# A change to a kernel

A Trainium2 kernel in raw Bass. Each change is traced through the code before it is run; then its result is given, and at the end why.

## The inputs

From the reference program:

~~~python
D_MODEL = 1024
BATCH = 1
SEQ = 512
DEPTH = 1
DEC_BATCH = 8
DEC_SEQ = 4
PAST_LEN = 1024
PAGE_SIZE = 128
HEAD_DIM = 64
D_RWKV = D_MODEL // 2
D_SB = D_MODEL // 2
H_RWKV = D_RWKV // HEAD_DIM
H_SB = D_SB // HEAD_DIM
N_BRANCH = 2
DECAY_LORA = max(32, int(round(1.8 * D_MODEL ** 0.5 / 32)) * 32)
AAA_LORA = max(32, int(round(1.8 * D_MODEL ** 0.5 / 32)) * 32)
GATE_LORA = max(32, int(round(0.6 * D_MODEL ** 0.8 / 32)) * 32)
D_FF = ((8 * D_MODEL // 3 + 127) // 128) * 128
W_IN_COLS = 3 * D_RWKV + 3 * D_SB + N_BRANCH * D_MODEL
Q_BLOCK = 128
SB_SCALE = HEAD_DIM ** -0.5
SB_BIAS_INIT = -6.0
LN_EPS = 1e-5
LNX_EPS = 64e-5
DN_ALPHA = (2.0 * DEPTH) ** 0.25
DN_BETA = (8.0 * DEPTH) ** -0.25
kernel_name = "rwkv7_stickbreaking_parallel_deepnorm_macaron_step"
~~~

The reference program's inputs, by name, type and shape:

~~~text
x_prompt: float32 [1, 512, 1024]
x_sample: float32 [8, 4, 1024]
cache_k: float32 [1, 80, 128, 8, 64]
cache_v: float32 [1, 80, 128, 8, 64]
state_wkv: float32 [1, 8, 8, 64, 64]
state_shift: float32 [1, 8, 1024]
page_table: int32 [8, 8]
ln1_g: float32 [1, 1024]
ln1_b: float32 [1, 1024]
ffn1_w_in: float32 [1, 1024, 5632]
ffn1_w_out: float32 [1, 2816, 1024]
w_in: float32 [1, 1024, 5120]
mu_rkv: float32 [1, 1536]
mu_wag: float32 [1, 3, 1024]
w0: float32 [1, 512]
w_w1: float32 [1, 1024, 64]
w_w2: float32 [1, 64, 512]
a0: float32 [1, 512]
a_w1: float32 [1, 1024, 64]
a_w2: float32 [1, 64, 512]
g_w1: float32 [1, 1024, 160]
g_w2: float32 [1, 160, 512]
k_k: float32 [1, 512]
k_a: float32 [1, 512]
r_k: float32 [1, 8, 64]
lnx_g: float32 [1, 512]
lnx_b: float32 [1, 512]
sb_bias: float32 [1, 8]
w_branch: float32 [1, 1024, 1024]
w_out: float32 [1, 1024, 1024]
ln2_g: float32 [1, 1024]
ln2_b: float32 [1, 1024]
ffn2_w_in: float32 [1, 1024, 5632]
ffn2_w_out: float32 [1, 2816, 1024]
ln3_g: float32 [1, 1024]
ln3_b: float32 [1, 1024]
~~~

## The kernel

This version passes the check below. Parts that the changes do not touch are left out, as marked.

~~~python
from contextlib import ExitStack
import numpy as np
import concourse.bass as bass
from concourse import mybir
from concourse.alu_op_type import AluOpType as ALU
F32 = mybir.dt.float32
F32R = mybir.dt.float32r
I32 = mybir.dt.int32
ACT = mybir.ActivationFunctionType
AX = mybir.AxisListType
P = 128
D_MODEL = 1024
KT = D_MODEL // P
SEQ = 512
NB = 8
DS = 4
TS = NB * DS
T = SEQ + TS
TX = T + NB
HALF = T // 2
HALFX = TX // 2
D_FF = 2816
FT = D_FF // P
FH = FT // 2
HD = 64
NH = 8
HP = NH // 2
PAGE = 128
N_PAGES = 8
N_PHYS = 80
PAST = PAGE * N_PAGES
CH = 64
LEVELS = 6
NT = SEQ // P
ALPHA = 2.0 ** 0.25
LN_EPS = 1e-5
LNX_EPS = 64e-5
DECAY = -float(np.exp(-0.5))
SCALE = HD ** -0.5
GL = 80
UNIT = 2048
MASKED = -30000.0
VEC = {}
NVEC = 0
# ... lines 45 to 50 left out
CST = {}
NCST = 0
# ... lines 53 to 57 left out
N_MASKS = (4 + LEVELS) * P
# ... lines 59 to 61 left out
    def put(name, a):
        c[:, CST[name]:CST[name] + a.shape[1]] = a
# ... lines 64 to 67 left out
    same = row // CH == col // CH
    put("score", np.concatenate([same & (row < col), same & (row <= col)], 1))
    same = row // DS == col // DS
# ... lines 71 to 82 left out
    seen = (DS - 1 - np.arange(DS)[None]) < row % DS
# ... lines 84 to 86 left out
def build(nc, io):
    ctx = ExitStack()
    with ctx:
        sems = {}
        def S(name):
            name = STEPS[name][0] if name in STEPS else name
            if name not in sems:
                sems[name] = ctx.enter_context(nc.semaphore(name))
            return sems[name]
        STEPS = {}
        def in_a_row(shared, steps, first=0):
            for name, times in steps:
                STEPS[name] = (shared, first, 1)
                first += times
        def in_turn(shared, *steps):
            for j, name in enumerate(steps):
                STEPS[name] = (shared, j + 1 - len(steps), len(steps))
        def step(name, n=1):
            shared, first, every = STEPS[name]
            return S(shared), first + every * n
# ... lines 107 to 121 left out
        ctx.enter_context(nc.sbuf_tensor("arena", [P, arena_bytes // 4], F32))
        class Region:
            def __init__(self, start, size):
                self.start, self.at, self.end = start, start, start + size
            def tensor(self, name, shape, dtype=F32):
                size = 4 * int(np.prod(shape[1:]))
                assert self.at + size <= self.end, (name, self.at + size - self.end)
                t = nc.alloc_sbuf_tensor_at(name, shape, dtype, offset=self.at)
                self.at += (size + 31) // 32 * 32
                return t
        whole = Region(base0, arena_bytes)
        def region(size):
            r = Region(whole.at, size)
            whole.at += size
            assert whole.at <= whole.end
            return r
        keepers = region((4 * (NVEC + P + KT * NB + 2 * TS) + 15 * 32 + 31) // 32 * 32 + 64)
        vecs = keepers.tensor("vecs", [P, NVEC])
        mean_w = keepers.tensor("mean_w", [P, P])
        eps = keepers.tensor("eps", [P, 2])
        spare = keepers.tensor("spare", [P, 1])
        before = keepers.tensor("before", [P, KT, NB])
        one_less = keepers.tensor("one_less", [P, HP])
        self4 = keepers.tensor("self4", [P, DS])
        ends = keepers.tensor("ends", [P, HP, 2])
        own_self = keepers.tensor("own_self", [P, 2, NB, DS])
        page_of = keepers.tensor("page_of", [1, NB * N_PAGES], I32)
        split_at = whole.at
        split_r = region(2 * 4 * KT * TX)
        xh = split_r.tensor("xh", [P, KT, TX], F32R)
# ... lines 152 to 164 left out
        temp_r.at = temp_at
# ... lines 166 to 169 left out
        big_bytes = 2 * 4 * FT * T + 128
        big_r = region(big_bytes)
        gh = big_r.tensor("gh", [P, FT, T], F32R)
        gl = big_r.tensor("gl", [P, FT, T], F32R)
        big_r.at = big_at
        proj = big_r.tensor("proj", [P, 20, TX])
        g_at = big_r.at
        big_r.at += 16 * TX * 4
        vt = big_r.tensor("vt", [P, NT + 1, 512])
        inner2 = big_r.tensor("inner2", [P, 512])
        inner2g = big_r.tensor("inner2g", [GL, 2, 512])
        big_r.at -= 4 * 1536
        ar_late = big_r.tensor("ar_late", [P, HP, 2, P])
        e_ex = big_r.tensor("e_ex", [P, HP, P])
        big_r.at = g_at
        lora = big_r.tensor("lora", [P, 6, TX])
        temp_r.at = temp_at
        temp_diff = temp_r.tensor("temp_diff", [P, 4, T])
        G_BYTES = 16 * TX * 4
        g_r = Region(g_at, G_BYTES)
        a_b = g_r.tensor("a_b", [P, HP, T])
        g_out = g_r.tensor("g_out", [P, HP, T])
# ... lines 192 to 200 left out
        psum = ctx.enter_context(nc.psum_tensor("psum", [P, 8, 512], F32))
        def vec(name, i):
            return vecs[:, VEC[name] + i:VEC[name] + i + 1]
        class Stage:
            def __init__(self, name, n, cols, first):
                self.name, self.n, self.cols, self.m0 = name, n, cols, first // 2
                assert first % 2 == 0 and n % 2 == 0
        stages, at = {}, 0
# ... lines 209 to 213 left out
        MERGE_COLS = [2 * D_MODEL, D_MODEL]
        MID_COLS = [2 * 1024, 2 * 8 * GL, 2 * 8 * GL, 3 * 512, 3 * 512, 2 * 512]
# ... lines 216 to 219 left out
        def load_unit(eng, s, m, src, cols):
            eng.wait_ge(hi_made[s], m + 1)
            eng.wait_ge(lo_made[s], m + 1)
            eng.dma_start(raw[s][:, 0:cols], src).then_inc(landed[s], 16)
        def make_hi(eng, s, m, cols, ready=None):
            if ready is None:
                eng.wait_ge(landed[s], (m + 1) * 16)
            else:
                eng.wait_ge(*ready)
            eng.wait_ge(used[s], m + 1)
            eng.activation(whi[s][:, 0:cols], raw[s][:, 0:cols], ACT.Copy).then_inc(hi_made[s], 1)
        def make_lo(eng, s, m, cols):
            eng.wait_ge(hi_made[s], m + 2)
            eng.tensor_tensor(wlo[s][:, 0:cols], raw[s][:, 0:cols], whi[s][:, 0:cols].bitcast(F32),
                              ALU.subtract).then_inc(lo_made[s], 1)
        def unit_ready(eng, s, m):
            eng.wait_ge(hi_made[s], m + 2)
            eng.wait_ge(lo_made[s], m + 2)
        def two_halves(bank, n=HALF):
            return psum[:, bank:bank + 2, 0:n]
        def halves(a):
            return a.rearrange("p (h n) -> p h n", h=2)
        def split_product(eng, bank, w_hi, w_lo, a_hi, a_lo, n, first, last, rows=P):
            mm = None
            for k, (w, a) in enumerate(((w_hi, a_hi), (w_hi, a_lo), (w_lo, a_hi))):
                for h in range(2):
                    mm = eng.matmul(psum[0:rows, bank + h, 0:n], w, a[:, h * n:(h + 1) * n],
                                    start=first and k == 0, stop=last and k == 2)
            return mm
        def cols_of(st, s):
            return st.cols if st.cols else MERGE_COLS[s]
        def sp_stage(eng, st, dram):
            with eng.Fori(0, st.n // 2) as i:
                for s in range(2):
                    load_unit(eng, s, i + st.m0, dram[bass.ds(i * 2 + s, 1)].rearrange("a p n -> (a p) n"),
                              st.cols)
        def pool_stage(eng, st):
            with eng.Fori(0, st.n // 2) as i:
                for s in range(2):
                    make_lo(eng, s, i + st.m0, cols_of(st, s))
        def pipelined(eng, st, work, next_cols, next_ready=None):
            def body(i, last):
                make_hi(eng, 1, i + st.m0, cols_of(st, 1))
                work(i, 0)
                if last:
                    if next_cols:
                        make_hi(eng, 0, i + st.m0 + 1, next_cols, next_ready)
                else:
                    make_hi(eng, 0, i + (st.m0 + 1), cols_of(st, 0))
                work(i, 1)
            with eng.Fori(0, st.n // 2 - 1) as i:
                body(i, False)
            body(st.n // 2 - 1, True)
# ... lines 273 to 286 left out
        def act_ffn_in(eng, st, r, next_cols):
            def work(i, s):
                eng.wait_ge(S(f"gate_done{s}"), i + (r * (FT // 2) + 1))
                eng.wait_ge(S(f"ffn_read{s}"), i + (r * (FT // 2) + 1))
                eng.activation(halves(sg[s][:]), two_halves(4 * s), ACT.Sigmoid)\
                   .then_inc(S(f"sigmoid_made{s}"), 1)
            pipelined(eng, st, work, next_cols)
# ... lines 294 to 327 left out
        def act_ffn_out(eng, st, next_cols):
            pipelined(eng, st, lambda i, s: None, next_cols)
# ... lines 330 to 342 left out
        def pe_norm(eng, n):
            eng.wait_ge(S("totalled"), (n + 1) * (KT + 1))
            for h in range(2):
                mm = eng.matmul(psum[:, 4 + h, 0:HALF], mean_w[:], total[:, h * HALF:(h + 1) * HALF],
                                start=True, stop=True)
            mm.then_inc(S("mean_done"), 1)
            for k in range(KT):
                eng.wait_ge(S("squared"), n * KT + k + 1)
                for h in range(2):
                    mm = eng.matmul(psum[:, 6 + h, 0:HALF], mean_w[:], sq[k % 2][:, h * HALF:(h + 1) * HALF],
                                    start=k == 0, stop=k == KT - 1)
                mm.then_inc(S("square_summed"), 1)
        def act_norm(eng, n, gname, bname, split):
            eng.activation(spare[:], eps[:, 0:1], ACT.Sqrt).then_inc(S("std_made"), 1)
            for k in range(KT):
                eng.wait_ge(S("centred"), n * KT + k + 1)
                if n * KT + k >= 2:
                    eng.wait_ge(S("square_summed"), n * KT + k - 1)
                eng.activation(sq[k % 2][:], y[:, k], ACT.Square).then_inc(S("squared"), 1)
            eng.wait_ge(S("square_summed"), (n + 1) * KT)
            eng.activation(halves(total[:]), two_halves(6), ACT.Sqrt, bias=eps[:, 0:1]).then_inc(S("std_made"), 1)
            for k in range(KT):
                eng.wait_ge(S("scaled"), n * KT + k + 1)
                if split:
                    eng.activation(xh[:, k, 0:T], y[:, k], ACT.Identity, bias=vec(bname, k))\
                       .then_inc(S("norm_hi"), 1)
                    eng.wait_ge(S("norm_hi"), n * KT + k + 1)
                eng.activation(y[:, k], y[:, k], ACT.Identity, bias=vec(bname, k)).then_inc(S("normed"), 1)
        def dve_norm(eng, n, gname, split):
            eng.wait_ge(S("mean_done"), n + 1)
            for k in range(KT):
                eng.tensor_tensor(halves(y[:, k]), halves(y[:, k]), two_halves(4), ALU.subtract)\
                   .then_inc(S("centred"), 1)
            eng.wait_ge(S("square_summed"), (n + 1) * KT)
            eng.wait_ge(S("std_made"), 2 * n + 2)
            eng.reciprocal(rstd[:], total[:]).then_inc(S("rstd_made"), 1)
            eng.wait_ge(S("rstd_made"), n + 1)
            eng.wait_ge(S("centred"), (n + 1) * KT)
            def low(k):
                eng.wait_ge(S("normed"), n * KT + k + 1)
                eng.tensor_tensor(xl[:, k, 0:T], y[:, k], xh[:, k, 0:T].bitcast(F32), ALU.subtract)\
                   .then_inc(S("norm_lo"), 1)
            for k in range(KT):
                eng.scalar_tensor_tensor(y[:, k], y[:, k], vec(gname, k), rstd[:], ALU.mult, ALU.mult)\
                   .then_inc(S("scaled"), 1)
                if split and k >= 2:
# ... lines 389 to 433 left out
        own_x = s_r.tensor("own_x", [P, 2, NB, HD])
        q_r = Region(y_r.start, 4 * HP * T)
        own_v = q_r.tensor("own_v", [P, 2, NB, HD])
        x_red = q_r.tensor("x_red", [P, 2, 2, HD])
        e_in_s = q_r.tensor("e_in_s", [P, HP, TS])
        p_r = Region(big_at, 12 * TX * 4)
        zs = [p_r.tensor(f"zs{s}", [P, 10 * P]) for s in range(2)]
        ls = [p_r.tensor(f"ls{s}", [P, 10 * P]) for s in range(2)]
        ob = [p_r.tensor(f"ob{s}", [P, SEQ]) for s in range(2)]
        k_r = Region(z_r.start, z_r.end - z_r.start)
        pages = [k_r.tensor(f"pages{s}", [P, 4, 512]) for s in range(4)]
        zsum = k_r.tensor("zsum", [P, 512])
        a_self_t = k_r.tensor("a_self_t", [TS, 2, P])
        a_t = k_r.tensor("a_t", [P, 2, N_PAGES, P])
        def cc(name, n=P, skip=0):
            at = CST[name] + skip
            return cst[:, at:at + n] if at < NCST - N_MASKS else masks[:, at - (NCST - N_MASKS):at - (NCST - N_MASKS) + n]
        def bcast(a, n):
            return a.unsqueeze(1).broadcast_to([a.shape[0], n, a.shape[1]])
        def each(a, n):
            return a.unsqueeze(2).broadcast_to([a.shape[0], a.shape[1], n])
        def samples(a):
            return a.rearrange("p (b t) -> p b t", t=DS)
        class Count:
            def __init__(self, name):
                self.name, self.n = name, 0
            def up(self, ins):
                self.n += 1
                ins.then_inc(S(self.name), 1)
                return self.n
            def wait(self, eng, n=None):
                eng.wait_ge(S(self.name), self.n if n is None else n)
        dve_steps = Count("dve_steps")
        def pe_pairs(eng, st, made, tile_ready=None):
# ... lines 468 to 480 left out
        def unit_banks(s, n=HALFX, rows=P):
            return psum[0:rows, 4 * s:4 * s + 4, 0:n]
        def act_pairs(eng, st, made, tile0, func_of, next_cols, next_ready=None):
            def work(i, s):
                eng.wait_ge(used[s], i + (st.m0 + 2))
                first = i * 4 + (tile0 + 2 * s)
                tiles = bass.ds(first, 2) if not isinstance(first, int) else slice(first, first + 2)
                dst = proj[:, tiles].rearrange("p t (h n) -> p (t h) n", h=2)
                eng.activation(dst, unit_banks(s), func_of).then_inc(S(f"{made}{s}"), 1)
            pipelined(eng, st, work, next_cols, next_ready)
        def mid_unit(q):
            return q % 2, stages["mid"].m0 + q // 2
# ... lines 493 to 520 left out
        def act_mid(eng):
# ... lines 522 to 538 left out
            eng.wait_ge(S("lora_summed"), 24)
            eng.activation(lora_g[:], lora_g[:], ACT.Sigmoid).then_inc(S("lora_inner"), 1)
            make_hi(eng, 0, stages["qk"].m0, stages["qk"].cols)
            for f in range(HP):
# ... lines 543 to 547 left out
        def dve_lora_weights(eng):
            c = dve_steps
            for q in range(3):
# ... lines 551 to 559 left out
                c.wait(eng)
                eng.tensor_tensor(w, w, mw, ALU.subtract).then_inc(S("lora_weights"), 1)
        def dve_shift(eng):
            c = dve_steps
# ... lines 564 to 592 left out
        def wait_w_in(eng):
            for s in range(2):
                eng.wait_ge(used[s], stages["qk"].m0 + 2 + 1)
        def prep_bank(n):
            return (6, 0, 2)[n % 3]
        def pe_prep(eng):
            def start(n):
                if n == 1:
                    eng.wait_ge(S("v_made"), 2)
                if n >= 3:
                    eng.wait_ge(*(step("k_norm", n - 2) if n - 3 < HP else step("lora_out", n - 2 - HP)))
                return prep_bank(n)
# ... lines 605 to 625 left out
        def act_prep(eng):
            eng.wait_ge(S("h_stored"), 16)
            for f in range(HP):
                eng.wait_ge(*step("k_summed", f + 1))
                eng.activation(halves(norms[:, f]), two_halves(prep_bank(f)), ACT.Sqrt).then_inc(S("k_norm"), 1)
            for f in range(HP):
                for q, (dst, func, bias) in enumerate(((ldec, ACT.Sigmoid, vec("w0", f)),
                                                       (a_b, ACT.Sigmoid, vec("a0", f)), (g_out, ACT.Copy, 0.0))):
                    eng.wait_ge(*step("lora_second", 3 * f + q + 1))
                    eng.activation(halves(dst[:, f]), two_halves(prep_bank(HP + 3 * f + q)), func, bias=bias)\
                       .then_inc(S("lora_out"), 1)
        def dve_keys(eng):
            for f in range(HP):
                eng.tensor_scalar(kk[:, f], proj[:, 4 + f, 0:T], vec("k_k", f), None, ALU.mult)\
                   .then_inc(S("k_scaled"), 1)
            dve_steps.up(eng.tensor_scalar(one_less[:], vecs[:, VEC["k_a"]:VEC["k_a"] + HP], -1.0, 1.0, ALU.mult, ALU.add))
# ... lines 642 to 665 left out
        def c_rows(c):
            return slice(c * CH, (c + 1) * CH)
        def par_rows(h):
            return slice(h % 2 * HD, h % 2 * HD + HD)
        def over_tiles(eng, body):
            with eng.Fori(0, NT - 1) as i:
                body(i, False)
            body(NT - 1, True)
        def cols_at(at, n=P):
            return slice(at, at + n) if isinstance(at, int) else bass.ds(at, n)
        SCORE_BANKS = (4, 5, 3, 6)
        SCALED = 6
        def act_wkv(eng):
            def decays(tile):
                cols = cols_at(tile * P)
                eng.activation(e_in[:], logp[:, :, cols], ACT.Exp).then_inc(S("decays"), 1)
                eng.activation(e_ex[:], ldec[:, :, cols], ACT.Exp).then_inc(S("decays"), 1)
                eng.activation(e_inv[:], logp[:, :, cols], ACT.Exp, scale=-1.0).then_inc(S("decays"), 1)
            def body(i, last_tile):
                for n, q in enumerate((0, 1, 2)):
# ... lines 686 to 693 left out
                eng.activation(ends[:], logp[:, :, cols_at(i * P)].rearrange("p h (c n) -> p h c n", c=2)[:, :, :, CH - 1],
                               ACT.Exp).then_inc(S("ends_made"), 1)
                if not last_tile:
                    eng.wait_ge(S("wkv_scaled"), i * SCALED + SCALED)
# ... lines 698 to 711 left out
        def pool_wkv(eng):
            def body(i, last_tile):
                eng.wait_ge(S("state_made"), i * 2 + 1)
                eng.tensor_copy(vf[:], proj[:, 8:12, cols_at(i * P)]).then_inc(S("v_copied"), 1)
                for l in range(LEVELS):
                    for g in range(2):
# ... lines 718 to 753 left out
        def dve_wkv(eng):
            def scaled(tile):
                cols = cols_at(tile * P)
                eng.wait_ge(S("decays"), tile * 3 + 3)
                for par in range(2):
                    rows = par_rows(par)
                    eng.tensor_tensor(ar[rows, :, par, 1], proj[rows, 0:4, cols], e_in[rows], ALU.mult)\
                       .then_inc(S("wkv_scaled"), 1)
                    eng.scalar_tensor_tensor(ar[rows, :, par, 0], kk[rows, :, cols], -1.0, e_ex[rows], ALU.mult,
                                             ALU.mult).then_inc(S("wkv_scaled"), 1)
                eng.tensor_tensor(bk[:, 0], a_b[:, :, cols], e_inv[:], ALU.mult).then_inc(S("wkv_scaled"), 1)
                eng.tensor_tensor(bk[:, 1], proj[:, 4:8, cols], e_inv[:], ALU.mult).then_inc(S("wkv_scaled"), 1)
            def body(i, last_tile):
                for n in range(NH):
# ... lines 768 to 792 left out
                for c in range(2):
# ... lines 794 to 799 left out
                    if c == 0:
                        for n in range(2):
                            eng.wait_ge(S(f"k_pages_used{n}"), i * 2 + 3)
                        eng.tensor_scalar(zp[:, :, cols_at(i * 256 + DS, 256)],
                                          psum[:, 7, :].rearrange("p (g n) -> p g n", g=2),
                                          SCALE, vec("sb_bias_rows", 0), ALU.mult, ALU.add).then_inc(S("z_read"), 1)
            scaled(0)
            dve_self_scores(eng)
            eng.wait_ge(S("masks_loaded"), 16)
            over_tiles(eng, body)
        def pe_k_unit(eng, i, n):
            if n == 0:
                eng.wait_ge(S("z_read"), i + 1)
            eng.wait_ge(S(f"k_pages_loaded{n % 2}"), i * 128 + 64 * (n // 2 + 1))
            for b in (2 * n, 2 * n + 1):
                g, rows = b // 4, slice(b % 4 * 32, b % 4 * 32 + 32)
                for hp in range(HP):
                    mm = eng.matmul(psum[rows, 7, g * 256:(g + 1) * 256], qb[hp][:, b].rearrange("p h t -> p (h t)"),
                                    k_pages[n % 2][:, b % 2, hp], start=g == 0 and hp == 0, stop=hp == HP - 1,
                                    skip_group_check=True)
            mm.then_inc(S(f"k_pages_used{n % 2}"), 1)
        def pe_self_scores(eng):
            eng.wait_ge(S("qb_made"), 2 + NH)
            for s in range(2):
                eng.wait_ge(S(f"qk_made{s}"), 3)
            for g in range(2):
                for hp in range(HP):
                    mm = eng.matmul(psum[:, 7, g * TS:(g + 1) * TS],
                                    qb[hp][:, 4 * g:4 * g + 4].rearrange("p b h t -> p (b h t)"),
                                    proj[:, 16 + hp, SEQ:T], start=g == 0 and hp == 0, stop=hp == HP - 1,
                                    skip_group_check=True)
            mm.then_inc(S("self_scored"), 1)
# ... lines 832 to 923 left out
        tokf = tok[:].rearrange("p a n -> p (a n)")
        xsf, sasf = (t[:].rearrange("p h n -> p (h n)") for t in (xs, sas))
        y_tok = wm[1][:].rearrange("p h n -> p (h n)")[:, 0:P]
        s_cols = slice(SEQ, T)
        last = 2 * NT + 1
        def act_wkv_s(eng):
            eng.wait_ge(S("state_made"), last)
            for dst, src, sc in ((e_in_s[:], logp, 1.0), (e_ex[:, :, 0:TS], ldec, 1.0), (e_inv[:, :, 0:TS], logp, -1.0)):
                eng.activation(dst, src[:, :, s_cols], ACT.Exp, scale=sc).then_inc(S("decays"), 1)
            eng.wait_ge(S("z_read"), NT + 1)
            eng.wait_ge(S("y_made"), NT + 1)
            eng.activation(cp[:], zp[:], ACT.Relu).then_inc(S("soft_p"), 1)
            eng.activation(lp[:], zp[:], ACT.Abs).then_inc(S("soft_p"), 1)
            eng.wait_ge(S("soft_p"), 2)
            eng.activation(lp[:], lp[:], ACT.Exp, scale=-1.0).then_inc(S("soft_p"), 1)
            eng.wait_ge(S("soft_p"), 3)
            eng.activation(lp[:], lp[:], ACT.Ln, bias=1.0).then_inc(S("soft_p"), 1)
            eng.wait_ge(*step("s_turned", 1))
            eng.activation(tokf[:, 0:3 * P], psum[:, 4, 0:3 * P], ACT.Copy).then_inc(S("s_tok"), 1)
# ... lines 943 to 946 left out
            eng.activation(sasf[:, 0:P], psum[:, 1, 0:P], ACT.Copy).then_inc(S("s_sa_made"), 1)
            eng.wait_ge(*step("s_y_turned", 1))
            eng.activation(kk[:, :, s_cols], psum[:, 1, 2 * P:3 * P].rearrange("p (h n) -> p h n", h=HP), ACT.Copy)\
               .then_inc(S("y_made"), 1)
        def pool_wkv_s(eng):
            eng.wait_ge(S("state_made"), last)
            eng.tensor_copy(vf[:].rearrange("p h n -> p (h n)")[:, 0:P].rearrange("p (h n) -> p h n", h=HP),
                            proj[:, 8:12, s_cols]).then_inc(S("s_v_copied"), 1)
            eng.wait_ge(*step("s_masked", 2))
            eng.wait_ge(*step("s_scaled", 4))
# ... lines 957 to 968 left out
            eng.wait_ge(S("sums_p"), 2)
            eng.tensor_tensor(zp[:], zp[:], cp[:], ALU.subtract).then_inc(S("soft_p_made"), 1)
        def dve_wkv_s(eng):
            r4 = lambda a: a.rearrange("p (h n) -> p h n", h=HP)
            eng.wait_ge(S("decays"), 3 * NT + 3)
            eng.scalar_tensor_tensor(r4(arf[:, 0:P]), kk[:, :, s_cols], -1.0, e_ex[:, :, 0:TS], ALU.mult, ALU.mult)\
               .then_inc(S("s_scaled"), 1)
            eng.tensor_tensor(r4(arf[:, P:2 * P]), proj[:, 0:4, s_cols], e_in_s[:], ALU.mult).then_inc(S("s_scaled"), 1)
            eng.tensor_tensor(r4(bkf[:, 0:P]), a_b[:, :, s_cols], e_inv[:, :, 0:TS], ALU.mult).then_inc(S("s_scaled"), 1)
            eng.tensor_tensor(r4(bkf[:, P:2 * P]), proj[:, 4:8, s_cols], e_inv[:, :, 0:TS], ALU.mult)\
# ... lines 979 to 1028 left out
        def pe_wkv_s(eng):
# ... lines 1030 to 1094 left out
            eng.wait_ge(*step("s_y_summed", 1))
            eng.transpose(psum[:, 1, 2 * P:3 * P], y_tok, cc("ident")).then_inc(S("s_y_turned"), 1)
        def pe_heads(eng):
            eng.wait_ge(S("y_made"), NT + 2)
            eng.wait_ge(*step("s_state", 2 * HP))
            def pair(bank, a):
                for h in range(2):
                    mm = eng.matmul(psum[:, bank + h, 0:HALF], cc("pair"), a[:, h * HALF:(h + 1) * HALF],
                                    start=True, stop=True)
                return mm
# ... lines 1105 to 1116 left out
        def act_heads(eng):
            for f in range(HP):
                eng.wait_ge(*step("y_centred", f + 1))
                eng.activation(t1[:, f], kk[:, f], ACT.Square).then_inc(S("y_squared"), 1)
                eng.wait_ge(*step("y_var", f + 1))
                eng.activation(halves(t2[:, f]), two_halves(4), ACT.Sqrt, bias=eps[:, 1:2], scale=1.0 / HD)\
                   .then_inc(S("y_std"), 1)
                eng.wait_ge(*step("o_a_made", f + 1))
                eng.wait_ge(S("soft_p_made"), 3)
                eng.activation(xh[:, f, 0:T], kk[:, f], ACT.Copy).then_inc(S("o_a_hi"), 1)
        def dve_heads(eng):
# ... lines 1128 to 1130 left out
            for f in range(HP):
# ... lines 1132 to 1146 left out
                eng.wait_ge(*step("bonus_made", f + 1))
                c.up(eng.scalar_tensor_tensor(kk[:, f], kk[:, f], vec("lnx_b", f), t3[:, f], ALU.add, ALU.add))
                c.wait(eng)
                eng.tensor_tensor(kk[:, f], kk[:, f], g_out[:, f], ALU.mult).then_inc(S("o_a_made"), 1)
            for f in range(HP):
                eng.wait_ge(*step("o_a_hi", f + 1))
                eng.tensor_tensor(xl[:, f, 0:T], kk[:, f], xh[:, f, 0:T].bitcast(F32), ALU.subtract)\
                   .then_inc(S("o_a_lo"), 1)
        OFF = {0: 4 * P, 2: 7 * P, 1: 8 * P}
        flat = psum[:].rearrange("p b n -> p (b n)")
        C_AT = 3 * 512
        def pe_scores(eng, h):
            if h:
                eng.wait_ge(S("z_made"), h)
            r, hp = par_rows(h), h // 2
            q, key = proj[r, 12 + hp], proj[r, 16 + hp]
            for kt in range(NT):
                mm = eng.matmul(flat[:, kt * P:(kt + 1) * P], key[:, kt * P:(kt + 1) * P], q[:, kt * P:(kt + 1) * P],
                                start=kt == 0, stop=True, skip_group_check=True)
            for n, kt in enumerate((0, 2, 1)):
                w = SEQ - (kt + 1) * P
                mm = eng.matmul(flat[:, OFF[kt]:OFF[kt] + w], key[:, kt * P:(kt + 1) * P], q[:, (kt + 1) * P:SEQ],
                                start=kt != 2, stop=True, skip_group_check=True)
            mm.then_inc(S("z_done"), 1)
        def pe_sums(eng, h):
            l = ls[h % 2]
            eng.wait_ge(S("soft_masked"), h + 1)
            if h:
                eng.wait_ge(S("exponents"), h)
            def add(at, src, n, first=False):
                return eng.matmul(flat[:, C_AT + at:C_AT + at + n], cc("suffix") if first else cc("ones"),
                                  l[:, src:src + n], start=first, stop=not first, skip_group_check=True)
            add(0, 0, 512, True)
            add(4 * P, 4 * P, 512, True)
            add(8 * P, 8 * P, 256, True)
            add(4 * P, P, P)
            add(5 * P, 8 * P, 2 * P)
            add(5 * P, 2 * P, 2 * P)
            add(6 * P, 7 * P, P)
            add(7 * P, 3 * P, P)
            add(8 * P, 2 * P, 2 * P)
            add(9 * P, 7 * P, P).then_inc(S("sums_done"), 1)
        def pe_values(eng, h):
            a, hp = zs[h % 2], h // 2
            eng.wait_ge(S("weights_made"), h + 1)
            if h % 2 == 0 and hp:
                eng.wait_ge(S("o_b_read"), 2 * hp)
            out = psum[par_rows(h), 6, :]
            v = lambda kt: vt[:, kt, h * HD:(h + 1) * HD]
            for kt in range(NT):
                eng.matmul(out[:, kt * P:(kt + 1) * P], v(kt), a[:, kt * P:(kt + 1) * P],
                           start=kt == 0, stop=False, skip_group_check=True)
            for kt in range(NT - 1):
                w = SEQ - (kt + 1) * P
                mm = eng.matmul(out[:, (kt + 1) * P:SEQ], v(kt), a[:, OFF[kt]:OFF[kt] + w],
                                start=False, stop=kt == NT - 2, skip_group_check=True)
            mm.then_inc(S("values_done"), 1)
        def pe_stick(eng):
            eng.wait_ge(*step("o_a_lo", HP))
# ... lines 1206 to 1214 left out
                if h:
                    pe_values(eng, h - 1)
                pe_samples(eng, h, "c")
        def act_stick(eng):
            def soft(h):
                l = ls[h % 2]
                eng.wait_ge(S("z_made"), h + 1)
                if h >= 2:
                    eng.wait_ge(S("sums_done"), h - 1)
                eng.activation(l[:], zs[h % 2][:], ACT.Abs).then_inc(S("soft"), 1)
                eng.wait_ge(S("soft"), 3 * h + 1)
                eng.activation(l[:], l[:], ACT.Exp, scale=-1.0).then_inc(S("soft"), 1)
                eng.wait_ge(S("soft"), 3 * h + 2)
                eng.activation(l[:], l[:], ACT.Ln, bias=1.0).then_inc(S("soft"), 1)
            def weights(h):
                eng.wait_ge(S("exponents_masked"), h + 1)
                eng.activation(zs[h % 2][:], zs[h % 2][:], ACT.Exp).then_inc(S("weights_made"), 1)
            def output(hp):
                eng.wait_ge(S("values_done"), 2 * hp + 2)
                if hp >= 2:
                    eng.wait_ge(S("o_b_lo"), hp - 1)
                eng.activation(ob[hp % 2][:], psum[:, 6, :], ACT.Copy).then_inc(S("o_b_read"), 1)
                eng.activation(xh[:, HP + hp, 0:SEQ], psum[:, 6, :], ACT.Copy).then_inc(S("o_b_read"), 1)
            act_samples(eng, -1)
            soft(0)
            for h in range(NH):
                act_samples(eng, h, "start")
                if h + 1 < NH:
                    soft(h + 1)
                act_samples(eng, h, "mid")
                weights(h)
                if h >= 2 and h % 2 == 0:
                    output(h // 2 - 1)
            output(HP - 1)
        def dve_stick(eng):
            def scaled(h):
                eng.wait_ge(S("z_done"), h + 1)
                if h >= 2:
                    eng.wait_ge(S("values_done"), h - 1)
                eng.tensor_scalar(zs[h % 2][:], flat[:, 0:10 * P], SCALE, vec("sb_bias", h), ALU.mult, ALU.add)\
                   .then_inc(S("z_made"), 1)
            def soft(h):
                eng.wait_ge(S("soft"), 3 * h + 3)
                eng.scalar_tensor_tensor(ls[h % 2][:], zs[h % 2][:], 0.0, ls[h % 2][:], ALU.max, ALU.add)\
                   .then_inc(S("soft_made"), 1)
            def exponents(h):
                eng.wait_ge(S("sums_done"), h + 1)
                eng.tensor_tensor(zs[h % 2][:], zs[h % 2][:], flat[:, C_AT:C_AT + 10 * P], ALU.subtract)\
                   .then_inc(S("exponents"), 1)
            dve_samples(eng, -1)
            scaled(0)
            soft(0)
            for h in range(NH):
                dve_samples(eng, h, "start")
                if h + 1 < NH:
                    scaled(h + 1)
                dve_samples(eng, h, "mid")
                exponents(h)
                if h + 1 < NH:
                    soft(h + 1)
        def pool_stick(eng):
            def select(a, fill):
                b = a[:, 0:4 * P].rearrange("p (k n) -> p k n", k=4)
                return eng.affine_select(out=b, in_=b, compare_op=ALU.is_gt, fill=fill, base=0,
                                         pattern=[[0, 4], [1, P]], channel_multiplier=-1)
            def soft(h):
                eng.wait_ge(S("soft_made"), h + 1)
                select(ls[h % 2], 0.0).then_inc(S("soft_masked"), 1)
            def low(hp):
                eng.wait_ge(S("o_b_read"), 2 * hp + 2)
                eng.tensor_tensor(xl[:, HP + hp, 0:SEQ], ob[hp % 2][:], xh[:, HP + hp, 0:SEQ].bitcast(F32),
                                  ALU.subtract).then_inc(S("o_b_lo"), 1)
            def h_low(q):
                eng.wait_ge(S("hh_made"), q + 1)
                two = slice(2 * q, 2 * q + 2)
                eng.tensor_tensor(hl[:, two], y[:, two], hh[:, two].bitcast(F32), ALU.subtract).then_inc(S("hl_made"), 1)
            soft(0)
            for h in range(NH):
                eng.wait_ge(S("exponents"), h + 1)
                select(zs[h % 2], MASKED).then_inc(S("exponents_masked"), 1)
                if h + 1 < NH:
                    soft(h + 1)
                if h >= 3 and h % 2 == 1:
                    low(h // 2 - 1)
                for q in {5: (0,), 6: (1, 2), 7: (3,)}.get(h, ()):
                    h_low(q)
            low(HP - 1)
        def page_registers(eng, places):
            return [eng.value_load(page_of[:, bass.ds(at, 1)], min_val=0, max_val=N_PHYS - 1) for at in places]
# ... lines 1304 to 1316 left out
        def sp_v_pages(eng, io):
            eng.wait_ge(*step("o_a_lo", HP))
            with eng.Fori(0, NB // 2) as i:
                for j in range(4):
                    regs = page_registers(eng, [i * (2 * N_PAGES) + (j // 2 * N_PAGES + N_PAGES - 1 - (j % 2 * 4 + p))
                                                for p in range(4)])
                    for p, reg in enumerate(regs):
                        if p == 0:
                            eng.wait_ge(S(f"pages_used{j}"), i + 1)
                        eng.dma_start(pages[j][:, p], io["cache_v"][bass.ds(reg, 1)].rearrange("a p n -> (a p) n"))\
                           .then_inc(S(f"pages_loaded{j}"), 16)
        def dve_qb(eng):
            for s in range(2):
                eng.wait_ge(S(f"qk_made{s}"), 3)
            for q in (qb_even, qb_odd):
                eng.memset(q[:], 0.0).then_inc(S("qb_made"), 1)
            eng.wait_ge(S("qb_made"), 2)
            for h in range(NH):
                r = par_rows(h)
                eng.tensor_copy(qb[h // 2][r, :, h], samples(proj[r, 12 + h // 2, s_cols])).then_inc(S("qb_made"), 1)
        SAMPLE_STEPS = {(0, "c"): ("turn", 0, 0), (1, "a"): ("turn", 0, 1), (1, "c"): ("turn_self", 0),
                        (2, "a"): ("values", 0), (2, "b"): ("values", 1), (2, "c"): ("values", 2),
# ... lines 1339 to 1382 left out
        def act_samples(eng, h, place=None):
            def turned(g, q):
                eng.wait_ge(S("wp_turn"), 2 * g + q + 1)
                eng.activation(a_t[:, g, 4 * q:4 * q + 4].rearrange("p a n -> p (a n)"), psum[:, 7, :], ACT.Copy)\
                   .then_inc(S("wp_turned"), 1)
            def self_turned(g):
                eng.wait_ge(S("self_turn"), g + 1)
                eng.activation(a_self_t[:, g], psum[0:TS, 7, 0:P], ACT.Copy).then_inc(S("self_turned"), 1)
            def output(g):
                eng.wait_ge(S("o_s_done"), g + 1)
                eng.activation(xh[:, HP:2 * HP, SEQ + 16 * g:SEQ + 16 * g + 16],
                               psum[:, 7, 0:64].rearrange("p (h n) -> p h n", h=HP), ACT.Copy).then_inc(S("o_s_hi"), 1)
            def h_high(q):
                if q == 0:
                    eng.wait_ge(S("h_back"), 16)
                two = slice(2 * q, 2 * q + 2)
                eng.activation(hh[:, two], y[:, two], ACT.Copy).then_inc(S("hh_made"), 1)
            if h == -1:
                eng.wait_ge(S("exponents_p"), 1)
                eng.activation(zp[:], zp[:], ACT.Exp).then_inc(S("wp_made"), 1)
            elif (h, place) == (1, "start"):
                turned(0, 0)
            elif (h, place) == (1, "mid"):
                turned(0, 1)
            elif (h, place) == (2, "start"):
                self_turned(0)
            elif (h, place) == (4, "start"):
                output(0)
            elif (h, place) == (4, "mid"):
                turned(1, 0)
            elif (h, place) == (5, "start"):
                turned(1, 1)
            elif (h, place) == (5, "mid"):
                self_turned(1)
                h_high(0)
                h_high(1)
            elif (h, place) == (6, "start"):
                h_high(2)
                h_high(3)
            elif (h, place) == (7, "mid"):
                output(1)
        def dve_samples(eng, h, place=None):
            def zsums(g):
                for half in range(2):
                    eng.wait_ge(S(f"pages_used{2 + half}"), 1 + 2 * g + 2)
                eng.tensor_tensor(zsum[:].rearrange("p (h n) -> p h n", h=NH),
                                  psum[:, 7, :].rearrange("p (h n) -> p h n", h=NH), each(cc("own_head", NH), HD),
                                  ALU.mult).then_inc(S("zsum_made"), 1)
            def output(g):
                eng.wait_ge(S("o_s_hi"), g + 1)
                cols = slice(SEQ + 16 * g, SEQ + 16 * g + 16)
                eng.tensor_tensor(xl[:, HP:2 * HP, cols], psum[:, 7, 0:64].rearrange("p (h n) -> p h n", h=HP),
                                  xh[:, HP:2 * HP, cols].bitcast(F32), ALU.subtract).then_inc(S("o_s_lo"), 1)
            if h == -1:
                eng.wait_ge(S("soft_p_made"), 3)
                eng.tensor_tensor(zp[:, :, 0:DS], zp[:, :, 0:DS], bcast(cc("cap", DS), 2), ALU.min)\
                   .then_inc(S("exponents_p"), 1)
            elif (h, place) == (0, "start"):
                eng.wait_ge(S("wp_made"), 1)
                for g in range(2):
                    own = cc("own_rows", NB, g * NB)
                    for t in range(DS):
                        eng.tensor_scalar(own_self[:, g, :, t], own, zp[:, g, DS - 1 - t:DS - t], None, ALU.mult)\
                           .then_inc(S("self_spread"), 1)
            elif (h, place) == (3, "mid"):
                zsums(0)
            elif (h, place) == (4, "start"):
                output(0)
            elif (h, place) == (7, "start"):
                zsums(1)
            elif (h, place) == (7, "mid"):
                output(1)
# ... lines 1455 to 1473 left out
        def act_merge(eng, st, next_cols):
            def work(i, s):
                if s == 0:
                    eng.wait_ge(used[0], i + (st.m0 + 2))
                    eng.wait_ge(S("gated"), i * 2 + 1)
                    for t in range(2):
                        gates = eng.activation(halves(sg[t][:]), two_halves(2 * t), ACT.Sigmoid)
                        if t:
                            gates.then_inc(S("gates_made"), 1)
            pipelined(eng, st, work, next_cols)
        def dve_merge(eng, st):
            with eng.Fori(0, KT) as i:
                one = lambda a: a[:, bass.ds(i, 1)].rearrange("p a n -> p (a n)")
                eng.wait_ge(used[1], i + (st.m0 + 2))
                eng.wait_ge(S("gates_made"), i + 2)
                eng.wait_ge(S("merged"), i * 3 + 1)
                for t in range(2):
                    eng.tensor_tensor(halves(u[t][:]), two_halves(4 + 2 * t), halves(sg[t][:]), ALU.mult)\
                       .then_inc(S("gated"), 1)
                eng.wait_ge(S("gated"), i * 2 + 3)
                eng.tensor_tensor(u[0][:], u[0][:], u[1][:], ALU.add).then_inc(S("merged"), 1)
                eng.wait_ge(S("merged"), i * 3 + 2)
                eng.tensor_copy(one(mh), u[0][:]).then_inc(S("merged"), 1)
                eng.wait_ge(S("merged"), i * 3 + 3)
                eng.tensor_tensor(one(ml), u[0][:], one(mh).bitcast(F32), ALU.subtract).then_inc(S("merged"), 1)
        def pe_out(eng, st):
            eng.wait_ge(S("merged"), 3 * KT + 1)
            with eng.Fori(0, st.n // 2) as i:
                for s in range(2):
                    unit_ready(eng, s, i + st.m0)
                    eng.wait_ge(S(f"mixed_in{s}"), i * 2 + 1)
                    for t in range(2):
                        for k in range(KT):
                            w = slice((t * KT + k) * P, (t * KT + k + 1) * P)
                            mm = split_product(eng, 4 * s + 2 * t, whi[s][:, w], wlo[s][:, w], mh[:, k], ml[:, k],
                                               HALF, k == 0, k == KT - 1)
                    mm.then_inc(used[s], 1)
# ... lines 1511 to 1526 left out
        def _(sp):
# ... lines 1528 to 1548 left out
            for s in range(2):
                sp.wait_ge(S(f"qk_made{s}"), 3)
            sp.dma_start(io["k_rows"], proj[:, 16:20, 0:T]).then_inc(S("out_stored"), 16)
            sp.dma_start(io["v_rows"][0:SEQ].rearrange("(t p) n -> p t n", p=P), vt[:, 0:NT]).then_inc(S("out_stored"), 16)
            sp.dma_start(io["v_rows"][SEQ:T], vt[0:TS, NT]).then_inc(S("out_stored"), 16)
            sp_k_pages(sp, io)
            sp.wait_ge(S("y_made"), NT + 1)
# ... lines 1556 to 1654 left out
        def _(dve):
# ... lines 1656 to 1664 left out
            for k in range(KT + 1):
# ... lines 1666 to 1672 left out
                dve.wait_ge(S("x_split"), 2 * k + 1)
                dve.tensor_tensor(lo, src, hi.bitcast(F32), ALU.subtract).then_inc(S("x_split"), 1)
            dve_ffn_in(dve, stages["ffn1_in"], 0)
            dve_ffn_out(dve, stages["ffn1_out"], 0)
# ... lines 1677 to 1693 left out
def tiles_of(w, k, n):
    return w.reshape(k, P, -1, n).transpose(2, 1, 0, 3)
def kernel(x_prompt, x_sample, cache_k, cache_v, state_wkv, state_shift, page_table,
# ... lines 1697 to 1708 left out
    packed += [np.tile(bias[None], (P, 1)), np.tile(np.repeat(bias, DS), 4)[:, None]]
    def ffn_in(w):
        t = tiles_of(w[0], KT, P)
        return np.stack([t[:FT], t[FT:]], 2).reshape(FT, P, UNIT)
    def ffn_out(w):
        t = tiles_of(w[0], FT, P)
        return t.reshape(KT, P, 2, FH * P).transpose(0, 2, 1, 3).reshape(2 * KT, P, FH * P)
    def pairs(w):
        t = tiles_of(w, KT, P)
        return t.reshape(-1, 2, P, KT * P).transpose(0, 2, 1, 3).reshape(-1, P, UNIT)
# ... lines 1719 to 1743 left out
    for n, v in ins.items():
        v = np.ascontiguousarray(v)
        arrays["in_" + n] = v
        io[n] = nc.dram_tensor("in_" + n, list(v.shape), mybir.dt.from_np(v.dtype), kind="ExternalInput").ap()
    for n, shape in outs.items():
        io[n] = nc.dram_tensor("out_" + n, shape, F32, kind="ExternalOutput").ap()
# ... lines 1750 to 1764 left out
~~~

## The check

Each version is built for the chip and then run in the instruction-level simulator with its race detector on. The run must end, and the outputs must be finite and agree with the reference within bounds. A version can fail by a data race, a semaphore race, a deadlock, NaN or inf, wrong values, a read of memory that it has not written, or a refusal by the build. The simulator fills memory that was never written with NaN and refuses most reads of bytes that still belong to an earlier tile. The race detector takes semaphore waits and drains, with what follows from them, as order. Queue order serves between TensorE's matmuls and transposes, except in the row-tile case below; on another engine it does not order a compute instruction's write after an earlier compute instruction's read, whatever the distance. It also counts as data races, when nothing orders them, two engines on one PSUM bank and 32-partition quadrant, reads included; two matmuls from different row tiles of one tiling mode into one bank and quadrant; and two Pool instructions in which different Q7 cores both read or both write the same 16 partitions, the cores being counted from each operand's start partition. A wait on an engine's compute instruction covers its earlier compute instructions. Most reads of SBUF or PSUM bytes last written under another tensor's name are refused, padding included.

## Change 1, to the kernel above

~~~diff
--- before.py
+++ after.py
@@ -139,7 +139,6 @@
         vecs = keepers.tensor("vecs", [P, NVEC])
         mean_w = keepers.tensor("mean_w", [P, P])
         eps = keepers.tensor("eps", [P, 2])
-        spare = keepers.tensor("spare", [P, 1])
         before = keepers.tensor("before", [P, KT, NB])
         one_less = keepers.tensor("one_less", [P, HP])
         self4 = keepers.tensor("self4", [P, DS])
@@ -178,6 +177,7 @@
         vt = big_r.tensor("vt", [P, NT + 1, 512])
         inner2 = big_r.tensor("inner2", [P, 512])
         inner2g = big_r.tensor("inner2g", [GL, 2, 512])
+        big_end = big_r.at
         big_r.at -= 4 * 1536
         ar_late = big_r.tensor("ar_late", [P, HP, 2, P])
         e_ex = big_r.tensor("e_ex", [P, HP, P])
@@ -353,7 +353,7 @@
                                     start=k == 0, stop=k == KT - 1)
                 mm.then_inc(S("square_summed"), 1)
         def act_norm(eng, n, gname, bname, split):
-            eng.activation(spare[:], eps[:, 0:1], ACT.Sqrt).then_inc(S("std_made"), 1)
+            eng.preload_act_table(ACT.Sqrt)
             for k in range(KT):
                 eng.wait_ge(S("centred"), n * KT + k + 1)
                 if n * KT + k >= 2:
@@ -374,7 +374,7 @@
                 eng.tensor_tensor(halves(y[:, k]), halves(y[:, k]), two_halves(4), ALU.subtract)\
                    .then_inc(S("centred"), 1)
             eng.wait_ge(S("square_summed"), (n + 1) * KT)
-            eng.wait_ge(S("std_made"), 2 * n + 2)
+            eng.wait_ge(S("std_made"), n + 1)
             eng.reciprocal(rstd[:], total[:]).then_inc(S("rstd_made"), 1)
             eng.wait_ge(S("rstd_made"), n + 1)
             eng.wait_ge(S("centred"), (n + 1) * KT)
@@ -445,6 +445,9 @@
         zsum = k_r.tensor("zsum", [P, 512])
         a_self_t = k_r.tensor("a_self_t", [TS, 2, P])
         a_t = k_r.tensor("a_t", [P, 2, N_PAGES, P])
+        zs.append(k_r.tensor("zs2", [P, 10 * P]))
+        q_r = Region(big_end - 4 * 1536, 4 * 1536)
+        q_pad = [q_r.tensor(f"q_pad{s}", [P, SEQ]) for s in range(2)]
         def cc(name, n=P, skip=0):
             at = CST[name] + skip
             return cst[:, at:at + n] if at < NCST - N_MASKS else masks[:, at - (NCST - N_MASKS):at - (NCST - N_MASKS) + n]
@@ -930,6 +933,7 @@
             eng.wait_ge(S("state_made"), last)
             for dst, src, sc in ((e_in_s[:], logp, 1.0), (e_ex[:, :, 0:TS], ldec, 1.0), (e_inv[:, :, 0:TS], logp, -1.0)):
                 eng.activation(dst, src[:, :, s_cols], ACT.Exp, scale=sc).then_inc(S("decays"), 1)
+            eng.preload_act_table_set("natural_log_exp_and_others")
             eng.wait_ge(S("z_read"), NT + 1)
             eng.wait_ge(S("y_made"), NT + 1)
             eng.activation(cp[:], zp[:], ACT.Relu).then_inc(S("soft_p"), 1)
@@ -1158,8 +1162,9 @@
         def pe_scores(eng, h):
             if h:
                 eng.wait_ge(S("z_made"), h)
-            r, hp = par_rows(h), h // 2
-            q, key = proj[r, 12 + hp], proj[r, 16 + hp]
+            hp = h // 2
+            eng.wait_ge(S("q_padded"), h + 3)
+            q, key = q_pad[h % 2], proj[:, 16 + hp]
             for kt in range(NT):
                 mm = eng.matmul(flat[:, kt * P:(kt + 1) * P], key[:, kt * P:(kt + 1) * P], q[:, kt * P:(kt + 1) * P],
                                 start=kt == 0, stop=True, skip_group_check=True)
@@ -1187,7 +1192,7 @@
             add(8 * P, 2 * P, 2 * P)
             add(9 * P, 7 * P, P).then_inc(S("sums_done"), 1)
         def pe_values(eng, h):
-            a, hp = zs[h % 2], h // 2
+            a, hp = zs[h % 3], h // 2
             eng.wait_ge(S("weights_made"), h + 1)
             if h % 2 == 0 and hp:
                 eng.wait_ge(S("o_b_read"), 2 * hp)
@@ -1221,20 +1226,21 @@
                 eng.wait_ge(S("z_made"), h + 1)
                 if h >= 2:
                     eng.wait_ge(S("sums_done"), h - 1)
-                eng.activation(l[:], zs[h % 2][:], ACT.Abs).then_inc(S("soft"), 1)
+                eng.activation(l[:], zs[h % 3][:], ACT.Abs).then_inc(S("soft"), 1)
                 eng.wait_ge(S("soft"), 3 * h + 1)
                 eng.activation(l[:], l[:], ACT.Exp, scale=-1.0).then_inc(S("soft"), 1)
                 eng.wait_ge(S("soft"), 3 * h + 2)
                 eng.activation(l[:], l[:], ACT.Ln, bias=1.0).then_inc(S("soft"), 1)
             def weights(h):
                 eng.wait_ge(S("exponents_masked"), h + 1)
-                eng.activation(zs[h % 2][:], zs[h % 2][:], ACT.Exp).then_inc(S("weights_made"), 1)
+                eng.activation(zs[h % 3][:], zs[h % 3][:], ACT.Exp).then_inc(S("weights_made"), 1)
             def output(hp):
                 eng.wait_ge(S("values_done"), 2 * hp + 2)
                 if hp >= 2:
                     eng.wait_ge(S("o_b_lo"), hp - 1)
                 eng.activation(ob[hp % 2][:], psum[:, 6, :], ACT.Copy).then_inc(S("o_b_read"), 1)
                 eng.activation(xh[:, HP + hp, 0:SEQ], psum[:, 6, :], ACT.Copy).then_inc(S("o_b_read"), 1)
+            eng.preload_act_table_set("natural_log_exp_and_others")
             act_samples(eng, -1)
             soft(0)
             for h in range(NH):
@@ -1249,18 +1255,28 @@
         def dve_stick(eng):
             def scaled(h):
                 eng.wait_ge(S("z_done"), h + 1)
-                if h >= 2:
-                    eng.wait_ge(S("values_done"), h - 1)
-                eng.tensor_scalar(zs[h % 2][:], flat[:, 0:10 * P], SCALE, vec("sb_bias", h), ALU.mult, ALU.add)\
+                if h >= 3:
+                    eng.wait_ge(S("values_done"), h - 2)
+                eng.tensor_scalar(zs[h % 3][:], flat[:, 0:10 * P], SCALE, vec("sb_bias", h), ALU.mult, ALU.add)\
                    .then_inc(S("z_made"), 1)
             def soft(h):
                 eng.wait_ge(S("soft"), 3 * h + 3)
-                eng.scalar_tensor_tensor(ls[h % 2][:], zs[h % 2][:], 0.0, ls[h % 2][:], ALU.max, ALU.add)\
+                eng.scalar_tensor_tensor(ls[h % 2][:], zs[h % 3][:], 0.0, ls[h % 2][:], ALU.max, ALU.add)\
                    .then_inc(S("soft_made"), 1)
             def exponents(h):
                 eng.wait_ge(S("sums_done"), h + 1)
-                eng.tensor_tensor(zs[h % 2][:], zs[h % 2][:], flat[:, C_AT:C_AT + 10 * P], ALU.subtract)\
+                eng.tensor_tensor(zs[h % 3][:], zs[h % 3][:], flat[:, C_AT:C_AT + 10 * P], ALU.subtract)\
                    .then_inc(S("exponents"), 1)
+            def pad(h):
+                if h >= 2:
+                    eng.wait_ge(S("z_done"), h - 1)
+                r = par_rows(h)
+                eng.tensor_copy(q_pad[h % 2][r], proj[r, 12 + h // 2, 0:SEQ]).then_inc(S("q_padded"), 1)
+            for q in q_pad:
+                eng.memset(q[:], 0.0).then_inc(S("q_padded"), 1)
+            eng.wait_ge(S("q_padded"), 2)
+            pad(0)
+            pad(1)
             dve_samples(eng, -1)
             scaled(0)
             soft(0)
@@ -1272,6 +1288,8 @@
                 exponents(h)
                 if h + 1 < NH:
                     soft(h + 1)
+                if h + 2 < NH:
+                    pad(h + 2)
         def pool_stick(eng):
             def select(a, fill):
                 b = a[:, 0:4 * P].rearrange("p (k n) -> p k n", k=4)
@@ -1291,7 +1309,7 @@
             soft(0)
             for h in range(NH):
                 eng.wait_ge(S("exponents"), h + 1)
-                select(zs[h % 2], MASKED).then_inc(S("exponents_masked"), 1)
+                select(zs[h % 3], MASKED).then_inc(S("exponents_masked"), 1)
                 if h + 1 < NH:
                     soft(h + 1)
                 if h >= 3 and h % 2 == 1:
@@ -1480,6 +1498,7 @@
                         gates = eng.activation(halves(sg[t][:]), two_halves(2 * t), ACT.Sigmoid)
                         if t:
                             gates.then_inc(S("gates_made"), 1)
+            eng.preload_act_table(ACT.Sigmoid)
             pipelined(eng, st, work, next_cols)
         def dve_merge(eng, st):
             with eng.Fori(0, KT) as i:
~~~

### Trace

1. Hunks in order.
 - `spare` [P,1] leaves `keepers`.
 - `big_end` records `big_r.at` after `inner2g`.
 - `act_norm`: the Sqrt into `spare`, which raised `std_made`, becomes `preload_act_table(ACT.Sqrt)`.
 - `dve_norm`: the `std_made` target goes from 2n+2 to n+1.
 - `zs2` (5120 bytes) is appended in `k_r`; `q_r` is rebound to the last 6144 bytes before `big_end`, holding `q_pad0/1`.
 - `act_wkv_s`, `act_stick`, `act_merge`: table preloads.
 - `pe_scores`: q from `q_pad[h % 2]`, keys over all 128 partitions, wait `q_padded >= h+3`.
 - Every `zs[h % 2]` becomes `zs[h % 3]`; `scaled` waits `values_done >= h-2` for h >= 3.
 - `dve_stick`: memsets and `pad(h)`; new semaphore `q_padded`.

2. `std_made`. Does the count still meet the wait? Per norm n, ACT now raises it once, at the Sqrt into `total`. Norm 0: DVE waits 1, met by that Sqrt. Norm 1: DVE waits 2, which also needs the second Sqrt. The old 2n+2 matched two increments per norm, so both sides dropped together. The Sqrt itself still waits `square_summed >= (n+1)*KT`, which covers PE's reads of `total`. No other printed line waits on `std_made`.

3. `spare`. The only printed reader or writer was the removed activation. Was that activation's read of `eps` carrying an order? It waited for nothing itself; the later Sqrt still reads `eps[:, 0:1]` on the same engine after further waits. The region size stays the same formula, so later addresses do not move. Left-out lines could name `spare`; none printed does.

4. Space for `q_pad`. Two tensors of 512*4 = 2048 bytes make 4096, within 6144. After `big_r.at -= 4 * 1536`, `ar_late` takes 4*2*128*4 = 4096 bytes from that same start and `e_ex` the next 2048. So `q_pad` lies exactly on `ar_late` and misses `e_ex`. The 6144 bytes are `inner2` (2048) plus `inner2g` (4096), so `vt`, still live for values, is not touched.

5. Do readers of `ar_late` finish before the DVE memsets? Its evident use is in the wkv phases, where PE reads it. `pe_wkv_s` ends with the transpose raising `s_y_turned`; ACT waits for it and raises `y_made` to NT+2; `pe_heads` waits for that. `dve_heads` produces `y_centred` and `o_a_made` from PE's pair sums (its waits are partly left out), and its last loop waits `o_a_hi`, which ACT raised after waiting `y_var` from PE. A wait on PE covers PE's earlier reads, so the memset in `dve_stick` is ordered after them.

6. Are `q_pad` bytes written under their own name before the read? The memsets cover [P, 512] of both tensors, counts 1 and 2. DVE waits 2, then `pad(0)` (rows 0-63 of `q_pad0`) gives 3 and `pad(1)` (rows 64-127 of `q_pad1`) gives 4. `scores(0)` waits 3, `scores(1)` waits 4, `scores(7)` waits 10; total increments are 2+8 = 10. Only DVE increments, in its own order. Closed by `eng.wait_ge(S("q_padded"), h + 3)`.

7. Reuse: `pad(2)` rewrites rows 0-63 of `q_pad0` after `z_done >= 1`, so `scores(0)` has read it. `pad(7)` waits `z_done >= 6`, that is `scores(5)`, the last reader of `q_pad1`. Head parity equals buffer parity, so the other 64 rows keep their zeros.

8. Values: K is now 128. The keys `proj[:, 16+hp]` hold both heads of the pair; the padded half of q is 0, and the keys there are finite because they were written for the other head. The product is unchanged. Both operands are fp32 in SBUF starting at partition 0, legal for TensorE; outputs stay in banks 0-2. Does `pad` read intact q? `p_r` covers 12*TX*4 bytes, tiles 0-11, so tile 12 onward stays, and the old `pe_scores` read those tiles through h=7.

9. `zs` with three slots. h=0,1,2 use slots 0,1,2 with no values wait. h=3 rewrites slot 0 after `values_done >= 1`, i.e. `values(0)`. h=7 rewrites slot 1 after `values_done >= 5`, i.e. `values(4)`. Each `values` waits `weights_made`, which follows Pool's `exponents_masked`, which follows DVE's `exponents`, so all users of a slot precede its rewrite. All of ACT, Pool, PE and DVE now index by 3 in the printed lines.

10. Did the looser `values_done` wait protect something else? `ls[h % 2]`: ACT `soft(h)` still waits `sums_done >= h-1`. Banks 0-2: `pe_scores` waits `z_made >= h`. Banks 3-5: `pe_sums` waits `exponents >= h`. Bank 6: `o_b_read` and `values_done` are unchanged. Each has its own wait.

11. Does `pad` make a cycle? `pad(h+2)` sits after DVE `exponents(h)` and `soft(h+1)`. `exponents(h)` needs `sums(h)`; `soft(h+1)` needs `z_made` h+2, hence `scores(h+1)`, and ACT's `sums_done >= h`. `scores(h+2)` waits `z_made` h+2. The order in `pe_stick` is partly left out; the printed tail is `values(h-1)` then samples "c". With `scores(h+1)` ahead of `sums(h)` in trip h, `scores(2)` in trip 1 needs `sums(0)` of trip 0 and `scores(1)`: earlier. Middle, `scores(5)` needs `sums(3)` and the DVE step (3,"mid"), whose `pages_used` work belongs to samples of trips 2 and 3. Last, `scores(7)` needs `sums(5)`. No cycle in the printed lines.

12. `zs2` space: `k_r` holds 32768 + 2048 + 1024 + 8192 + 5120 = 49152 bytes. The size of `z_r` is left out, so the limit cannot be tested; `tensor()` would assert. First writer is DVE `scaled(2)`, after `z_done >= 3`, itself after PE's `o_a_lo` wait, so earlier-phase readers are done; that full write precedes ACT's read through `z_made >= 3`. Last reader is `values(5)`.

13. Rebinding `q_r`: its printed uses (`own_v`, `x_red`, `e_in_s`) come before. Does `hh`, written from h=5, hit `q_pad`? Its place is left out. From `proj` at `big_at`, 44160+35328+10240+6144 = 95872 = `big_bytes`, so the tail holds nothing else printed but `ar_late` and `e_ex`.

14. Preloads. The Trainium skill's activation page says `natural_log_exp_and_others` has both exp and ln, and cheap functions such as relu, copy and abs are in every set. That serves Relu, Abs, Exp, Ln and Copy. A load touches no tensor; the builder's own acceptance of these calls is not shown.

15. Weighing. No printed line yields a race, a stall or a wrong value. Riskiest is the `q_pad` overlay and its reuse, closed by the `z_done >= h-1` wait in `pad` and the PE waits ahead of the memset. Remaining doubts are the unseen `z_r` size, one more semaphore and the hidden `pe_stick` order. A pass is forecast.

Verdict before the run: it passes the check (chance of passing: 79 in 100).

### Result

The version passed the check.

## Why change 1 passed

A near version failed with a data race:

~~~text
RaceCondition: Serialization hazard (Pool instruction with Q7 core 0 reading SBUF partitions 64-79 then Pool instruction with Q7 core 4 reading SBUF partitions 64-79): the earlier instruction is Pool instruction #143 and engine Pool is only synchronized with Pool instructions through #142 when the current instruction issues; two Q7 cores both reading, or both writing, the same 16 SBUF partitions at the same time can corrupt data and hang the Pool engine (seen on trn2 hardware). Make the Pool engine wait for the earlier instruction's completion before it issues the current one.
Earlier instruction:
[cut]
~~~

From that version to this one:

~~~diff
--- before.py
+++ after.py
@@ -1268,4 +1268,14 @@
                 eng.tensor_tensor(zs[h % 3][:], zs[h % 3][:], flat[:, C_AT:C_AT + 10 * P], ALU.subtract)\
                    .then_inc(S("exponents"), 1)
+            def pad(h):
+                if h >= 2:
+                    eng.wait_ge(S("z_done"), h - 1)
+                r = par_rows(h)
+                eng.tensor_copy(q_pad[h % 2][r], proj[r, 12 + h // 2, 0:SEQ]).then_inc(S("q_padded"), 1)
+            for q in q_pad:
+                eng.memset(q[:], 0.0).then_inc(S("q_padded"), 1)
+            eng.wait_ge(S("q_padded"), 2)
+            pad(0)
+            pad(1)
             dve_samples(eng, -1)
             scaled(0)
@@ -1279,4 +1289,6 @@
                 if h + 1 < NH:
                     soft(h + 1)
+                if h + 2 < NH:
+                    pad(h + 2)
         def pool_stick(eng):
             def select(a, fill):
@@ -1287,9 +1299,4 @@
                 eng.wait_ge(S("soft_made"), h + 1)
                 select(ls[h % 2], 0.0).then_inc(S("soft_masked"), 1)
-            def pad(h):
-                if h >= 2:
-                    eng.wait_ge(S("z_done"), h - 1)
-                r = par_rows(h)
-                eng.tensor_copy(q_pad[h % 2][r], proj[r, 12 + h // 2, 0:SEQ]).then_inc(S("q_padded"), 1)
             def low(hp):
                 eng.wait_ge(S("o_b_read"), 2 * hp + 2)
@@ -1300,14 +1307,6 @@
                 two = slice(2 * q, 2 * q + 2)
                 eng.tensor_tensor(hl[:, two], y[:, two], hh[:, two].bitcast(F32), ALU.subtract).then_inc(S("hl_made"), 1)
-            eng.wait_ge(*step("s_y_turned", 1))
-            for q in q_pad:
-                eng.memset(q[:], 0.0).then_inc(S("q_padded"), 1)
-            eng.wait_ge(S("q_padded"), 2)
-            pad(0)
-            pad(1)
             soft(0)
             for h in range(NH):
-                if h + 2 < NH:
-                    pad(h + 2)
                 eng.wait_ge(S("exponents"), h + 1)
                 select(zs[h % 3], MASKED).then_inc(S("exponents_masked"), 1)
~~~

The version passes because the half-partition copies run on VectorE: `pad` is defined and called in `dve_stick`, as `eng.tensor_copy(q_pad[h % 2][r], proj[r, 12 + h // 2, 0:SEQ])`. The Pool core rule, taken from the message and the check's text, concerns only Pool instructions, so a copy starting at partition 64 is harmless there.

In the near version the same copies sat in `pool_stick`. A Pool copy whose operand starts at partition 64 has core 0 reading 64-79; the 128-partition `select(ls[0], 0.0)` in `soft(0)` has core 4 reading 64-79. The likely pair is `pad(1)`, as #143, and that select. Pool's wait there, `soft_made`, reaches back through `z_done` to `scores(0)`, which waits `q_padded` at 3: that covers `pad(0)`, likely #142, and not `pad(1)`. This fits "only synchronized with Pool instructions through #142".

After the move Pool keeps its full-height work. On VectorE, `eng.wait_ge(S("z_done"), h - 1)` orders each rewrite after PE's read, and `eng.wait_ge(S("q_padded"), h + 3)` orders PE after the copy. The near version's `s_y_turned` wait went too; the printed `o_a_hi` wait at the end of `dve_heads` comes before the memsets.

On a chip. No chip run of this version is shown, and a pass in the simulator leaves that open.

The trace in hindsight. The forecast was right. Steps 6 and 7 decided it: only VectorE raises `q_padded`, totals 10, and each buffer is rewritten after its last reader. No step asked what `pad` would meet on Pool.

Step 13 is false: "the tail holds nothing else printed but `ar_late` and `e_ex`". `inner2` and `inner2g` lie there too (2048 + 4096 bytes), as step 4 states, and so does the end of `gl`, which with `gh` fills all but the last 128 bytes of the region.

Step 3 is false in part: "later addresses do not move" holds for the regions after `keepers`, but inside `keepers` the tensors from `before` on start 32 bytes lower. That does no harm, because they still fit and are reached by name.

Steps 5, 11 and 12 rested partly on left-out lines (`dve_heads`, `pe_stick`, the size of `z_r`). The pass settles, for the simulator, that 49152 bytes fit in `k_r`, that the preloads build, that one more semaphore is available, and that the stick phase ends.

To carry over. When half-partition copies are added or moved between engines, check on Pool whether an operand starting at partition 64 meets a neighbouring Pool instruction starting at 0 without a wait that covers the earlier one.
